# A change to a kernel

A Trainium2 kernel in Tile. Each change is traced through the code before it is run; then its result is given, and at the end why.

## The inputs

From the reference program:

~~~python
D_MODEL = 1024
BATCH = 1
SEQ = 1024
DEPTH = 1
HEAD_DIM = 64
SB_HEADS = 8
SB_WIDTH = SB_HEADS * HEAD_DIM
CONV_GROUPS = 4
CONV_WIDTH_CH = CONV_GROUPS * HEAD_DIM
MEM_HEADS = 4
MEM_WIDTH = MEM_HEADS * HEAD_DIM
MIX_WIDTH = SB_WIDTH + CONV_WIDTH_CH + MEM_WIDTH
N_MEM = 256
CONV_K = 3
SB_BLOCK = 128
EPS = 1e-6
SPLIT_POINTS = [
    SB_WIDTH,
    2 * SB_WIDTH,
    3 * SB_WIDTH,
    3 * SB_WIDTH + CONV_WIDTH_CH,
    3 * SB_WIDTH + 2 * CONV_WIDTH_CH,
    3 * SB_WIDTH + 3 * CONV_WIDTH_CH,
    3 * SB_WIDTH + 3 * CONV_WIDTH_CH + MEM_WIDTH,
]
PROJ_WIDTH = 3 * SB_WIDTH + 3 * CONV_WIDTH_CH + MEM_WIDTH + MIX_WIDTH
kernel_name = "hymba_sbattn_shortconv_memxattn"
_first_inputs = setup_inputs
_narrow_inputs = setup_inputs
~~~

The reference program's inputs, by name, type and shape:

~~~text
x: float32 [1, 1024, 1024]
mem: float32 [1, 256, 1024]
g_in: float32 [1, 1024]
w_in: float32 [1, 1024, 3584]
conv_w: float32 [1, 3, 256]
conv_b: float32 [1, 256]
g_mem: float32 [1, 1024]
w_mem_kv: float32 [1, 1024, 512]
g_sb_out: float32 [1, 512]
g_conv_out: float32 [1, 256]
g_mem_out: float32 [1, 256]
w_out: float32 [1, 1024, 1024]
g_final: float32 [1024]
~~~

## The kernel

This version passes the check below. Parts that the changes do not touch are left out, as marked.

~~~python
from contextlib import ExitStack
import heapq
import numpy as np
import concourse.bass as bass
import concourse.tile as tile
from concourse import mybir
from concourse._compat import with_exitstack
F32 = mybir.dt.float32
F32R = mybir.dt.float32r
BF16 = mybir.dt.bfloat16
AF = mybir.ActivationFunctionType
ALU = mybir.AluOpType
AX = mybir.AxisListType
P = 128
T = 1024
D = 1024
KC = D // P
TB = T // P
NMEM = 256
EPS = 1e-6
QSCALE = 0.125
H = 512
WARM = 8
HALVES = (slice(0, H), slice(H, 2 * H))
class View:
    def __init__(self, tile, steps, shadow):
        self.tile, self.steps, self.shadow = tile, steps, shadow
    @property
    def shape(self):
        return self.shadow.shape
    def _with(self, step, shadow):
        return View(self.tile, self.steps + [step], shadow)
    def __getitem__(self, i):
        return self._with(lambda ap: ap[i], self.shadow[i])
# ... lines 35 to 46 stand in the diff
        return self._with(lambda ap: ap.unsqueeze(n), self.shadow)
    def broadcast_to(self, shape):
        return self._with(lambda ap: ap.broadcast_to(shape), self.shadow)
    def real(self):
        ap = self.tile.real()
# ... lines 52 to 74 stand in the diff
        if self.made is None:
            kw = {"bufs": self.pool.tags[self.tag]} if self.tag in self.pool.tags else {}
            self.made = self.pool.pool.tile(self.size, self.dt, tag=self.tag, name=self.name, **kw)
        return self.made
class Pool:
    def __init__(self, plan, name, tags, **kw):
        self.plan, self.tags, self.psum = plan, tags, "space" in kw
# ... lines 82 to 93 stand in the diff
    def __init__(self, plan, names):
# ... lines 95 to 102 stand in the diff
class Plan:
    def __init__(self, ctx, tc):
        self.ctx, self.tc, self.nc = ctx, tc, tc.nc
        self.slots, self.uid, self.ops, self.prio = {}, 0, [], 0.0
        for e in ("tensor", "vector", "scalar", "gpsimd", "sync"):
            setattr(self, e, Engine(self, (e,)))
        self.either = Engine(self, ("vector", "gpsimd"))
    def record(self, engines, call, args, kw):
        o = Op()
# ... lines 112 to 136 stand in the diff
            if kw["stop"]:
                outs[0].tile.closed = o.n
        o.tiles = list({id(v.tile): v.tile for v in ins + outs}.values())
# ... lines 140 to 171 stand in the diff
        free = dict(self.slots)
        held = {}
# ... lines 174 to 180 stand in the diff
            for e in o.engines:
                ready[e].append(o)
        for o in self.ops:
            if not o.left:
                arm(o, 0.0)
# ... lines 186 to 200 stand in the diff
            if not fits:
                return None
            if e == "scalar":
# ... lines 204 to 207 left out
        while done < len(self.ops):
            for e in ready:
                while idle[e] <= now:
                    o = pick(e)
                    if o is None:
                        break
                    cost = o.cost[e]
# ... lines 215 to 250 stand in the diff
        order = self.lay_out()
        def real(x):
            return x.real() if isinstance(x, View) else x
# ... lines 254 to 258 left out
def hymba_kernel(ctx, tc, xT, xr, wp, wv, memT, memr, wmem, cols, eye, wout, gfin, out):
    PSUM = bass.MemoryType.PSUM
    nc = Plan(ctx, tc)
# ... lines 262 to 270 stand in the diff
    dram.psum = False
    row = dram.tile([TB, P], F32, "row")
    def bank(tag):
# ... lines 274 to 281 stand in the diff
        return ap.bitcast(F32)
    col = one([P, 32], F32, "col")
    gin = lambda k: col[:, k : k + 1]
    gmem = lambda k: col[:, 8 + k : 9 + k]
# ... lines 286 to 292 stand in the diff
    ones = one([P, 2], F32R, "ones")
    onesf = one([P, 2], F32, "onesf")
    rstd, rq, nrq, sums = (one([P, TB], F32, n) for n in ("rstd", "rq", "nrq", "sums"))
    rb = one([P, T], F32, "rb")
    rstdm = one([P, 2], F32, "rstdm")
    rg = one([P, 3, TB], F32, "rg")
    sumsm = one([P, 2, 2], F32, "sumsm")
    gsum = [one([P, TB], F32, f"gsum{g}") for g in range(3)]
    ssf = one([P, TB, 4], F32, "ssf")
# ... lines 302 to 346 stand in the diff
    nc.sync.dma_start(out=ident, in_=eye)
    inv_rms(rstd, sums, TB, D)
    nc.sync.dma_start(out=row.rearrange("j p -> p j"), in_=rstd)
# ... lines 350 to 378 stand in the diff
        ps = [bank("pj"), bank("pj")]
        steps = [(i, k) for i in range(2) for k in range(KC)]
        if both:
            steps = [(i, k) for k in range(KC) for i in range(2)]
        for i, k in steps:
            hf = HALVES[i]
            for a, (ww, xx) in enumerate(((wh, xh), (wh, xl), (wl, xh))):
                first = k == 0 and a == 0
                nc.tensor.matmul(ps[i], lhsT=ww[:, k, :], rhs=xx[k][:, hf], start=first,
                                 stop=(k == KC - 1 and a == 2), prio=FILL + fills[0] + (0 if both else 0.4 * i),
                                 after=after if first else ())
            if k == KC - 1:
                keep, nc.prio = nc.prio, EVAC + fills[0]
# ... lines 392 to 414 stand in the diff
            nc.tensor.transpose(tr[:, i * P : (i + 1) * P], blk, ident)
        wh = att.tile([P, H], F32R, "wth")
        wl = att.tile([P, H], F32R, "wtl")
# ... lines 418 to 421 left out
    def put_y(y, av, a, t0):
        own, oth = (slice(0, 64), slice(64, 128)) if a == 0 else (slice(64, 128), slice(0, 64))
        for c in range(0, av.shape[1], 256):
            tmp = small.tile([P, 256], F32, "avt")
            nc.scalar.copy(tmp[own], av[oth, c : c + 256])
            o = nc.vector.tensor_tensor(y[own, t0 + c : t0 + c + 256], av[own, c : c + 256], tmp[own], op=ALU.add)
        return o
    def scores(st, sp, b):
# ... lines 430 to 436 stand in the diff
            z = bank("z")
            m0 = c0 if c1 - c0 >= 256 else c1 - 256
            for s, qq in enumerate((st["q"], st["qs"])):
# ... lines 440 to 463 stand in the diff
            wh, wl = transposed([blk(sgs[0], j + 1), blk(sgs[1], j + 1), blk(sgs[0], j)] + ([blk(sgs[1], j)] if g else []))
            for jj, c in ((1, slice(0, 256)), (0, slice(256, H if g else 256 + P))):
                for n, w in enumerate((wh, wl)):
                    nc.tensor.matmul(av[:, 0 : c.stop - c.start], lhsT=key(j + jj), rhs=w[:, c],
                                     start=(g == 0 and jj == 1 and n == 0),
# ... lines 469 to 487 stand in the diff
            o = apply(sgs, sp, p, a)
        return o
    def mem_head(h, qf, mk, mv):
        unit[0] += 1
# ... lines 492 to 498 stand in the diff
            sm = small.tile([P, 4], F32, "sm")
            e = att.tile([P, 4, NMEM], F32, "sg0", "e")
            for t2 in range(2):
                z = bank("z")
                z3 = z.rearrange("p (t m) -> p t m", m=NMEM)
                two = slice(2 * t2, 2 * t2 + 2)
                t = 4 * tq + 2 * t2
                for u in range(2):
                    for s, qq in enumerate((q, qs)):
                        nc.tensor.matmul(z3[:, u], lhsT=qq[:, (t + u) * P : (t + u + 1) * P],
                                         rhs=mk[:, h, :], start=(s == 0), stop=(s == 1))
                nc.vector.tensor_reduce(mx[:, two], z3, axis=AX.X, op=ALU.max)
# ... lines 511 to 520 stand in the diff
                w2 = transposed([e[:, b, mb * P : (mb + 1) * P] for b in range(4)])
                for a, w in enumerate(w2):
# ... lines 523 to 571 stand in the diff
        def evac_c(ps, hf):
            c1.append(stage())
            nc.vector.tensor_tensor(c1[-1], ps, rb[:, hf], op=ALU.mult)
# ... lines 575 to 583 left out
        for n, hf in enumerate(HALVES):
# ... lines 585 to 596 left out
    def mem_kv():
        fills[0] += 1
        nc.prio = EVAC + 40
        for j in range(2):
            for n, hf in enumerate(HALVES):
                xs = stage()
                nc.sync.dma_start(out=xs, in_=memr[j][:, hf])
# ... lines 604 to 609 stand in the diff
            nc.prio = SPLIT + fills[0]
            ms = stage([P, 2, NMEM])
            nc.sync.dma_start(out=ms, in_=memT[k2])
# ... lines 613 to 618 left out
            wh, wl = load_w(wmem[k2], [P, 2, H])
            nc.prio = FILL + fills[0]
            for m in range(2):
                for kk in range(2):
                    for a, (ww, mm) in enumerate(((wh, mh), (wl, mh), (wh, ml))):
# ... lines 624 to 631 stand in the diff
            nc.scalar.activation(mkf[m], acc[m][:, 0:NMEM], AF.Copy, scale=rstdm[:, m : m + 1])
            src = acc[m][:, NMEM:H].rearrange("p (h d) -> p h d", d=64)
# ... lines 634 to 640 stand in the diff
                                    mkf[m][:, c * P : (c + 1) * P], ident)
        for c in range(2):
            for a in range(2):
                head_stacks(mk[:, 2 * c + a], tr[:, c * NMEM : (c + 1) * NMEM], a)
        return mk, mv
    last = {}
# ... lines 647 to 690 stand in the diff
        lo = xpool.tile([P, D], F32R, "X", "wol")
        raw = RAW[n][0].tile([P, D], F32, RAW[n][1], "wor")
        nc.sync.dma_start(out=raw, in_=wout[c])
        for hf in HALVES:
            nc.scalar.copy(hi[:, hf], raw[:, hf])
            nc.either.tensor_tensor(lo[:, hf], raw[:, hf], f(hi[:, hf]), op=ALU.subtract)
        woh[c], wol[c] = hi, lo
# ... lines 698 to 711 stand in the diff
            todo = [(0, 0, H), (0, H, D), (1, 0, H), (1, H, D), (2, 0, H), (2, H, H + 256), (2, H + 256, D)]
        sj = ssf[:, j]
        for n, c0, c1 in todo:
            g, cs, tag = groups[n]
            ps = bank("av" if c0 > H else tag)
            pc = slice(0, c1 - c0)
            for c in cs:
                for a, (yy, ww) in enumerate(((yh, woh), (yh, wol), (yl, woh))):
                    nc.tensor.matmul(ps[:, pc], lhsT=yy[:, c, :], rhs=ww[c][:, c0:c1],
                                     start=(c == cs[0] and a == 0), stop=(c == cs[-1] and a == 2))
# ... lines 722 to 728 stand in the diff
                    nc.vector.tensor_tensor(acc[:, 0:H], acc[:, 0:H], gf[:, 0:H], op=ALU.mult)
        total = sj[:, 1:2]
        nc.vector.scalar_tensor_tensor(total, sj[:, 0:1], D * EPS, sj[:, 2:3], op0=ALU.add, op1=ALU.add)
# ... lines 732 to 737 left out
        for hf in HALVES:
            nc.sync.dma_start(out=out[j][:, hf], in_=acc[:, hf])
    nc.emit()
def kernel(**inputs):
# ... lines 742 to 747 left out
    w_in = a["w_in"][0]
    starts = list(range(0, 1024, 128)) + list(range(1536, 3584, 128))
    w_tiles = [w_in[:, s : s + 128].reshape(KC, P, P).transpose(1, 0, 2) for s in starts]
    def column(v):
        return np.asarray(v).reshape(-1, P).T
    conv_w = a["conv_w"][0]
    cols = np.concatenate(
# ... lines 755 to 757 left out
        + [column(a["conv_b"][0])], axis=1)
    arrays = {
# ... lines 760 to 766 stand in the diff
        "cols": cols,
        "eye": np.eye(P, dtype=np.float32),
# ... lines 769 to 773 left out
    args = [nc.dram_tensor(k, v.shape, mybir.dt.from_np(v.dtype), kind="ExternalInput").ap()
            for k, v in arrays.items()]
# ... lines 776 to 781 left out
~~~

## The check

Each version is built for the chip and then run in the instruction-level simulator with its race detector on. The run must end, and the outputs must be finite and agree with the reference within bounds. A version can fail by a data race, a semaphore race, a deadlock, NaN or inf, wrong values, a read of memory that it has not written, or a refusal by the build. The simulator fills memory that was never written with NaN and refuses most reads of bytes that still belong to an earlier tile. Tile gives a tile its slot at its first write; tiles of one tag take their slots in the order in which the code first writes them, while other ready work may be reordered; a deadlock over slots is found when the kernel is built.

## Change 1, to the kernel above

~~~diff
--- before.py
+++ after.py
@@ -35,12 +35,29 @@
     def bitcast(self, dt):
         return self._with(lambda ap: ap.bitcast(dt), self.shadow)
     def rearrange(self, what, **sizes):
-        s = self.shadow
-        if what == "p (h d) -> p h d":
-            s = s.reshape(s.shape[0], s.shape[1] // sizes["d"], sizes["d"])
-        elif what == "p (t m) -> p t m":
-            s = s.reshape(s.shape[0], s.shape[1] // sizes["m"], sizes["m"])
+        s, shape = self.shadow, []
+        for n, part in zip(self.shadow.shape, self.groups(what.split("->")[0])):
+            known = [sizes.get(x) for x in part]
+            rest = n // int(np.prod([k for k in known if k]))
+            shape += [k or rest for k in known]
+        s = s.view()
+        if "dram" not in self.tile.tag and self.tile.dt is not None and what != "j p -> p j" and "->" in what:
+            s.shape = shape
         return self._with(lambda ap: ap.rearrange(what, **sizes), s)
+    @staticmethod
+    def groups(side):
+        out, inside = [], None
+        for x in side.replace("(", " ( ").replace(")", " ) ").split():
+            if x == "(":
+                inside = []
+            elif x == ")":
+                out.append(inside)
+                inside = None
+            elif inside is None:
+                out.append([x])
+            else:
+                inside.append(x)
+        return out
     def partition_broadcast(self, n):
         return self._with(lambda ap: ap.partition_broadcast(n), self.shadow)
     def unsqueeze(self, n):
@@ -52,23 +69,31 @@
         for step in self.steps:
             ap = step(ap)
         return ap
-    def region(self):
-        s, base = self.shadow, self.tile.base
-        at = s.__array_interface__["data"][0] - base.__array_interface__["data"][0]
+    def regions(self):
+        base = self.tile.base
+        at = self.shadow.__array_interface__["data"][0] - base.__array_interface__["data"][0]
         width = base.strides[0]
-        r0, c0 = divmod(at, width)
-        rows = cols = 0
-        for n, st in zip(s.shape, s.strides):
+        dims = [(n, st) for n, st in zip(self.shadow.shape, self.shadow.strides) if n > 1]
+        starts, rows, cols = [at], 0, 0
+        dims.sort(key=lambda d: d[1])
+        for n, st in dims:
             if st >= width:
                 rows += (n - 1) * (st // width)
+            elif st <= cols + 1:
+                cols += (n - 1) * st
             else:
-                cols += (n - 1) * st
-        return r0, r0 + rows + 1, c0, c0 + cols + 1
+                starts = [x + i * st for x in starts for i in range(n)]
+        out = []
+        for x in starts:
+            r0, c0 = divmod(x, width)
+            out.append((r0, r0 + rows + 1, c0, c0 + cols + 1))
+        return out
 class Buffer(View):
     def __init__(self, pool, shape, dt, tag, name):
         self.pool, self.size, self.dt, self.tag, self.name = pool, list(shape), dt, tag, name
         self.base = np.lib.stride_tricks.as_strided(
             np.zeros(1, np.int8), shape, [int(np.prod(shape[n + 1:])) for n in range(len(shape))])
+        self.loose = False
         self.made, self.users, self.accesses, self.closed = None, 0, [], None
         super().__init__(self, [], self.base)
     def real(self):
@@ -82,12 +107,14 @@
         self.pool = plan.ctx.enter_context(plan.tc.tile_pool(name=name, bufs=1, **kw))
         for t, n in tags.items():
             plan.slots[t] = n
-    def tile(self, shape, dt, tag, name=None):
+    def tile(self, shape, dt, tag, name=None, loose=False):
         self.plan.uid += 1
-        return Buffer(self, shape, dt, tag, f"{name or tag}_{self.plan.uid}")
+        b = Buffer(self, shape, dt, tag, f"{name or tag}_{self.plan.uid}")
+        b.loose = loose
+        return b
 class Op:
     __slots__ = ("n", "engines", "call", "args", "kw", "prio", "needs", "then", "left", "tiles", "ready",
-                 "table", "start", "engine", "nbytes", "cost")
+                 "table", "start", "engine", "nbytes", "cost", "port", "at")
 def views(args, kw):
     return [x for x in (*args, *kw.values()) if isinstance(x, View)]
 class Engine:
@@ -95,8 +122,8 @@
         self.plan, self.names = plan, names
     def __getattr__(self, call):
         return lambda *args, **kw: self.plan.record(self.names, call, args, kw)
-COST = {"vector": (0.13, 0.00108), "scalar": (0.17, 0.00084), "gpsimd": (0.3, 0.0023)}
-LAG = {"tensor": 0.22, "vector": 0.1, "scalar": 0.1, "gpsimd": 0.12}
+LAG = {"tensor": 0.22, "vector": 0.06, "scalar": 0.06, "gpsimd": 0.06, "sync": 0.0}
+SLACK = 0.3
 TABLES = {AF.Sigmoid: 1, AF.Exp: 2}
 TABLE_LOAD = 1.3
 PATIENCE = 6.0
@@ -112,25 +139,26 @@
         o.n, o.engines, o.call, o.prio = len(self.ops), engines, call, kw.pop("prio", self.prio)
         after = kw.pop("after", ())
         o.args, o.kw, o.ready, o.start = args, kw, 0.0, None
-        outs = [kw[k] for k in ("out", "accum_out") if k in kw]
-        if "out" not in kw:
-            outs.append(args[0])
+        outs = [kw["out"] if "out" in kw else args[0]]
+        if "accum_out" in kw:
+            outs.append(kw["accum_out"])
         o.nbytes = int(np.prod(next(x for x in (*outs, *views(args, kw)) if isinstance(x, View)).shape)) * 4
         outs = [x for x in outs if isinstance(x, View)]
         ins = [x for x in views(args, kw) if not any(x is y for y in outs)]
         needs = {a.n for a in after}
         for v, writes in [(x, False) for x in ins] + [(x, True) for x in outs]:
-            r = (0, P, 0, 1 << 30) if v.tile.pool.psum and engines != ("tensor",) else v.region()
-            keep = []
-            for q, n, wrote in v.tile.accesses:
-                hit = q[0] < r[1] and r[0] < q[1] and q[2] < r[3] and r[2] < q[3]
-                if hit and (writes or wrote) and n != o.n:
-                    needs.add(n)
-                    if writes and r[0] <= q[0] and q[1] <= r[1] and r[2] <= q[2] and q[3] <= r[3]:
-                        continue
-                keep.append((q, n, wrote))
-            keep.append((r, o.n, writes))
-            v.tile.accesses = keep
+            whole = v.tile.pool.psum and engines != ("tensor",)
+            for r in [(0, P, 0, 1 << 30)] if whole else v.regions():
+                keep = []
+                for q, n, wrote in v.tile.accesses:
+                    hit = q[0] < r[1] and r[0] < q[1] and q[2] < r[3] and r[2] < q[3]
+                    if hit and (writes or wrote) and n != o.n:
+                        needs.add(n)
+                        if writes and r[0] <= q[0] and q[1] <= r[1] and r[2] <= q[2] and q[3] <= r[3]:
+                            continue
+                    keep.append((q, n, wrote))
+                keep.append((r, o.n, writes))
+                v.tile.accesses = keep
         if call == "matmul":
             if kw["start"] and outs[0].tile.closed is not None:
                 needs.add(outs[0].tile.closed)
@@ -140,32 +168,34 @@
         for t in o.tiles:
             t.users += 1
         o.table = next((TABLES[x] for x in args if x in TABLES), None) if call == "activation" else None
-        o.needs, o.then, o.left = needs, [], len(needs)
+        o.needs, o.then, o.left, o.at = needs, [], len(needs), 0.0
         for n in needs:
             self.ops[n].then.append(o)
         width = int(np.prod(outs[0].shape[1:])) if outs else 0
+        inpsum = any(v.tile.pool.psum for v in ins)
+        o.port = False
         if call == "matmul":
-            o.cost = {"tensor": width * 0.00042 + 0.014}
-            if kw["rhs"].shape[-1] <= P:
-                o.cost = {"tensor": 0.1}
+            width = int(np.prod(kw["rhs"].shape[1:]))
+            o.cost = {"tensor": width * 0.00042 + 0.014 if width > P else 0.1}
         elif call == "transpose":
             o.cost = {"tensor": 0.089}
         elif call == "dma_start":
             o.cost = {engines[0]: 0.06}
+        elif call == "memset":
+            o.cost = {e: 0.1 + 0.0011 * width for e in engines}
         else:
-            o.cost = {e: COST[e][0] + COST[e][1] * width for e in engines}
+            pointers = sum(isinstance(kw.get(k), View) for k in ("scale", "bias"))
+            wide = max([width] + [int(np.prod(v.shape[1:])) for v in ins]) if call == "tensor_reduce" else width
+            o.cost = {"vector": 0.16 + 0.00105 * wide, "gpsimd": 0.18 + 0.00218 * wide,
+                      "scalar": 0.18 + 0.00086 * wide + (0.09 if pointers else 0) + (0.2 if "accum_out" in kw else 0)}
             if call == "tensor_tensor_scan":
-                o.cost = {"vector": 0.42 + 0.0023 * width}
-            elif call == "memset":
-                o.cost = {e: 0.1 + 0.0011 * width for e in engines}
-            elif call == "tensor_reduce":
-                o.cost = {"vector": 0.13 + 0.00108 * 512}
-            elif call in ("tensor_tensor", "scalar_tensor_tensor") and not any(v.tile.pool.psum for v in ins):
-                o.cost = {e: c * (1.15 if e == "vector" else 1.0) for e, c in o.cost.items()}
-            if "accum_out" in kw:
-                o.cost["scalar"] += 0.19
-            o.cost = {e: c + 0.09 * sum(isinstance(kw.get(k), View) for k in ("scale", "bias")) if e == "scalar" else c
-                      for e, c in o.cost.items()}
+                o.cost = {"vector": 0.16 + 0.00208 * width}
+            elif call == "scalar_tensor_tensor":
+                o.cost = {e: c + 0.06 for e, c in o.cost.items()}
+            elif kw.get("op") == ALU.pow:
+                o.cost["gpsimd"] = 0.8 + 0.12 * width
+            o.port = engines[0] in ("vector", "gpsimd") and len(ins) > 1 and not inpsum
+        o.cost = {e: o.cost[e] for e in engines}
         self.ops.append(o)
         return o
     def lay_out(self):
@@ -174,7 +204,7 @@
         ready = {e: [] for e in ("tensor", "vector", "scalar", "gpsimd", "sync")}
         idle = dict.fromkeys(ready, 0.0)
         events, table, wire = [], None, 0.0
-        done, now = 0, 0.0
+        done, now, port = 0, 0.0, {"vector": 0.0, "gpsimd": 0.0}
         order = []
         def arm(o, t):
             o.ready = t
@@ -186,15 +216,15 @@
         turn, nth, given = {}, {}, {}
         for o in self.ops:
             for t in o.tiles:
-                if t not in nth:
+                if t not in nth and not t.loose:
                     nth[t] = turn.get(t.tag, 0)
                     turn[t.tag] = nth[t] + 1
         def room(o):
             want = {}
             for t in o.tiles:
                 if t not in held:
-                    want.setdefault(t.tag, []).append(nth[t])
-            return all(free.get(t, 1 << 30) >= len(n) and max(n) < given.get(t, 0) + len(n) for t, n in want.items())
+                    want.setdefault(t.tag, []).append(nth.get(t, -1))
+            return all(free.get(t, 1 << 30) >= len(n) and max(n) < given.get(t, 0) + sum(x >= 0 for x in n) for t, n in want.items())
         def pick(e):
             fits = [o for o in ready[e] if o.start is None and room(o)]
             ready[e] = [o for o in ready[e] if o.start is None]
@@ -215,36 +245,52 @@
                     if e == "scalar" and o.table not in (None, table):
                         cost += TABLE_LOAD
                         table = o.table
+                    begin = now
+                    if o.port:
+                        other = port["gpsimd" if e == "vector" else "vector"]
+                        begin = max(now, other)
+                        port[e] = begin + cost
                     o.start, o.engine = now, e
                     order.append(o)
                     for t in o.tiles:
                         if t not in held:
                             held[t] = True
                             free[t.tag] = free.get(t.tag, 1 << 30) - 1
-                            given[t.tag] = given.get(t.tag, 0) + 1
-                    idle[e] = now + cost
+                            given[t.tag] = given.get(t.tag, 0) + (0 if t.loose else 1)
+                    idle[e] = begin + cost
                     if o.call == "dma_start":
                         wire = max(wire, now + 0.3) + o.nbytes / 380e3
                         end = wire + 1.8
                     else:
-                        end = now + cost + LAG[e]
-                    heapq.heappush(events, (end, o.n, o))
-                    heapq.heappush(events, (idle[e], -1, None))
+                        end = begin + cost
+                    heapq.heappush(events, (end, 1, o.n, o))
+                    heapq.heappush(events, (idle[e], 0, 0, None))
             assert events, [(o.engines, o.call, [t.name for t in o.tiles]) for o in self.ops if o.start is None][:8]
             now = events[0][0]
             while events and events[0][0] <= now:
-                _, _, o = heapq.heappop(events)
+                _, kind, _, o = heapq.heappop(events)
                 if o is None:
                     continue
+                if kind == 2:
+                    arm(o, now)
+                    continue
+                if kind == 3:
+                    for t in o.tiles:
+                        t.users -= 1
+                        if not t.users:
+                            free[t.tag] += 1
+                    continue
                 done += 1
+                heapq.heappush(events, (now + LAG[o.engine] + SLACK, 3, o.n, o))
                 for q in o.then:
                     q.left -= 1
+                    if q.engines != (o.engine,):
+                        q.at = max(q.at, now + LAG[o.engine] + (SLACK if q.engines[0] == "tensor" else 0.0))
                     if not q.left:
-                        arm(q, now)
-                for t in o.tiles:
-                    t.users -= 1
-                    if not t.users:
-                        free[t.tag] += 1
+                        if q.at > now:
+                            heapq.heappush(events, (q.at, 2, q.n, q))
+                        else:
+                            arm(q, now)
         self.length = now
         return order
     def emit(self):
@@ -262,9 +308,9 @@
     const = Pool(nc, "const", {})
     xpool = Pool(nc, "xpool", {"X": 16})
     wring = Pool(nc, "wring", {"wraw": 1, "whi": 2, "wlo": 2})
-    stg = Pool(nc, "stg", {"stg": 6})
-    vyp = Pool(nc, "vyp", {"s4": 10})
-    att = Pool(nc, "att", {"qk": 2, "q": 2, "qs": 2, "k": 2, "sg0": 2, "sg1": 2, "F": 3, "wth": 3, "wtl": 3})
+    stg = Pool(nc, "stg", {"stg": 4})
+    vyp = Pool(nc, "vyp", {"va": 1, "vb": 1, "y0": 1, "y1": 1})
+    att = Pool(nc, "att", {"qh": 1, "ql": 1, "kh": 1, "kl": 1, "q": 2, "qs": 2, "k": 2, "sg0": 2, "sg1": 2, "F": 2, "wth": 3, "wtl": 2})
     small = Pool(nc, "small", {"avt": 1, "mx": 2, "sm": 2, "part": 2})
     psum = Pool(nc, "psum", {"pj": 2, "z": 2, "tr": 2, "av": 2}, space=PSUM)
     dram = Pool(nc, "dram", {}, space=bass.MemoryType.DRAM)
@@ -274,8 +320,6 @@
         return psum.tile([P, H], F32, tag)
     def stage(shape=None, dt=F32):
         return stg.tile(shape or [P, H], dt, "stg")
-    def slot(shape, dt, name):
-        return vyp.tile(shape, dt, "s4", name)
     def one(shape, dt, name):
         return const.tile(shape, dt, name, name)
     def f(ap):
@@ -286,7 +330,7 @@
     gout = lambda c: col[:, 16 + c : 17 + c]
     cw = lambda cc, i: col[:, 24 + 3 * cc + i : 25 + 3 * cc + i]
     cb = lambda cc: col[:, 30 + cc : 31 + cc]
-    M = one([P, 642], BF16, "mask")
+    M = one([P, 640], BF16, "mask")
     ident = one([P, P], F32, "ident")
     nc.vector.memset(M, 0.0)
     nhalf = one([P, 8], F32, "nhalf")
@@ -302,45 +346,70 @@
     def inv_rms(dst, src, width, n):
         nc.vector.tensor_scalar(dst, src, 1.0 / n, EPS, op0=ALU.mult, op1=ALU.add)
         nc.gpsimd.tensor_tensor(dst, dst, nhalf[:, 0:width], op=ALU.pow)
-    vps = [bank("pj"), bank("pj"), bank("z"), bank("z"), bank("tr"), bank("tr"), bank("av"), bank("av")]
-    for _ in range(WARM):
-        nc.tensor.matmul(vps[7], lhsT=M[:, 0:P], rhs=M[:, 0:H], start=True, stop=True)
+    vps = [bank("tr"), bank("tr"), bank("av"), bank("av")]
+    for n in range(WARM):
+        nc.tensor.matmul(vps[n % 4], lhsT=M[:, 0:P], rhs=M[:, 0:H], start=n < 4, stop=False)
     nc.vector.memset(nhalf, -0.5)
     nc.vector.memset(onesf, 1.0)
     nc.vector.tensor_copy(ones, onesf)
     nc.sync.dma_start(out=col, in_=cols)
     warm = one([P, 2], F32, "warm")
     nc.scalar.copy(warm, onesf)
-    XTAGS = ("sg0", "qk", "qk", "q", "q", "qs", "qs", "sg0")
+    ATT, EVAC, SPLIT, FILL, POST = 1000.0, 300.0, 400.0, 5000.0, 20000.0
+    XTAGS = ("sg0", "sg0", "qh", "ql", "kh", "kl", "q", "qs")
     xh, xl = [], []
+    w0 = []
+    for pool, tag in ((wring, "wraw"), (att, "k")):
+        w0.append((pool.tile([P, KC, P], F32, tag, "w0"), wring.tile([P, KC, P], F32R, "whi"),
+                   wring.tile([P, KC, P], F32R, "wlo")))
+    ps0 = [[bank("pj"), bank("pj")], [bank("z"), bank("z")]]
     for k in range(KC):
         nc.prio = float(k)
         h = xpool.tile([P, T], F32R, "X", "xh")
         l = xpool.tile([P, T], F32R, "X", "xl")
-        ws, wh, wl = stage(), att.tile([P, H], F32R, "wth", "wsh"), att.tile([P, H], F32R, "wtl", "wsl")
         xs = att.tile([P, T], F32, XTAGS[k], "xs")
         parts = [slice(0, P), slice(P, 2 * P), slice(2 * P, H), slice(H, T)] if k == 0 else [slice(0, T)]
-        nc.sync.dma_start(out=ws, in_=wv[k])
+        if k % 2 == 0:
+            ws = stage([P, 2, 256])
+            wh, wl = att.tile([P, 2, 256], F32R, "wth", "wsh"), att.tile([P, 2, 256], F32R, "wtl", "wsl")
+            nc.sync.dma_start(out=ws, in_=wv[0, k // 2])
         for c in parts:
             nc.sync.dma_start(out=xs[:, c], in_=xT[k][:, c])
+        for n in range(2):
+            if k in (0, 2, 4):
+                c = slice(k, KC if k == 4 else k + 2)
+                nc.sync.dma_start(out=w0[n][0][:, c], in_=wp[4 * n][:, c])
         for n, c in enumerate(parts):
             nc.scalar.activation(h[:, c], xs[:, c], AF.Copy, scale=gin(k))
-            if n == 0:
+            if n == 0 and k % 2 == 0:
                 (nc.vector.tensor_copy if k == 0 else nc.scalar.copy)(wh, ws)
-                nc.gpsimd.tensor_tensor(wl, ws, f(wh), op=ALU.subtract)
+                nc.either.tensor_tensor(wl, ws, f(wh), op=ALU.subtract)
             nc.vector.scalar_tensor_tensor(l[:, c], xs[:, c], gin(k), f(h[:, c]), op0=ALU.mult, op1=ALU.subtract)
         xh.append(h)
         xl.append(l)
-        passes = [(a, j) for a in range(3) for j in range(TB)]
+        if k in (0, 2, 4):
+            for raw, hi, lo in w0:
+                c = slice(k, KC if k == 4 else k + 2)
+                nc.scalar.copy(hi[:, c], raw[:, c])
+                nc.either.tensor_tensor(lo[:, c], raw[:, c], f(hi[:, c]), op=ALU.subtract)
+        def block(j):
+            for a, (xx, ww) in enumerate(((h, wh), (h, wl), (l, wh))):
+                nc.tensor.matmul(vps[j // 2][:, (j % 2) * 256 : (j % 2 + 1) * 256], lhsT=xx[:, j * P : (j + 1) * P],
+                                 rhs=ww[:, k % 2, :], start=False,
+                                 stop=(k == KC - 1 and a == 2 and j % 2 == 1))
+        def column(n, i):
+            for a, (ww, xx) in enumerate(((w0[n][1], h), (w0[n][1], l), (w0[n][2], h))):
+                nc.tensor.matmul(ps0[n][i], lhsT=ww[:, k, :], rhs=xx[:, HALVES[i]], start=(k == 0 and a == 0),
+                                 stop=(k == KC - 1 and a == 2))
+        todo = [(block, j) for j in range(TB)] + [(column, n, i) for i in range(2) for n in range(2)]
         if k == KC - 1:
-            passes = [(a, j) for j in range(TB) for a in range(3)]
-        for a, j in passes:
-            xx, ww = ((h, wh), (h, wl), (l, wh))[a]
-            nc.tensor.matmul(vps[j], lhsT=xx[:, j * P : (j + 1) * P], rhs=ww,
-                             start=(k == 0 and a == 0), stop=(k == KC - 1 and a == 2))
+            todo = [(column, n, i) for n in (1, 0) for i in range(2)] + [(block, j) for j in range(TB)]
+        for t in todo:
+            t[0](*t[1:])
     nc.prio = 3.5
+    rows = vyp.tile([P, 4, T], F32, "vb", "rows")
     for j in range(TB):
-        xs = slot([P, T], F32, "xs")
+        xs = rows[:, j] if j < 4 else vyp.tile([P, T], F32, f"y{j % 2}", "xs")
         nc.sync.dma_start(out=xs, in_=xr[j])
         nc.scalar.activation(xs, xs, AF.Square, accum_out=sums[:, j : j + 1])
     nc.prio = 8.0
@@ -350,29 +419,44 @@
     nc.sync.dma_start(out=rb, in_=row.rearrange("j p -> (j p)").partition_broadcast(P))
     nc.vector.tensor_scalar(rq, rstd, QSCALE, None, op0=ALU.mult)
     nc.vector.tensor_scalar(nrq, rstd, -QSCALE, None, op0=ALU.mult)
-    nc.vector.tensor_copy(M[:, 1 : P + 1], ident)
-    nc.prio = 9.0
-    vh = [[slot([P, 4, 2, P], F32R, "vh") for _ in range(2)] for _ in range(4)]
-    for j in range(TB):
-        v3 = vps[j].rearrange("p (h d) -> p h d", d=64)
-        for p in range(4):
-            dst = vh[p][j // 4][:, j % 4]
-            src = v3[:, 2 * p : 2 * p + 2, :]
-            nc.scalar.activation(dst[:, :, 0:64], src, AF.Copy, scale=rstd[:, j : j + 1])
-            nc.vector.scalar_tensor_tensor(dst[:, :, 64:128], src, rstd[:, j : j + 1],
-                                           f(dst[:, :, 0:64]), op0=ALU.mult, op1=ALU.subtract)
-    ATT, EVAC, SPLIT, FILL, POST = 1000.0, 300.0, 400.0, 5000.0, 20000.0
+    nc.vector.tensor_copy(M[:, 0:P], ident)
+    vh = [vyp.tile([P, 4, T], F32R, t, "vh") for t in ("va", "vb")]
+    def put_v(ps, g, j):
+        src = ps[:, (j % 2) * 256 : (j % 2 + 1) * 256].rearrange("p (h d) -> p h d", d=64)
+        hi, lo = (vh[g][:, :, j * P + c : j * P + c + 64] for c in (0, 64))
+        nc.scalar.activation(hi, src, AF.Copy, scale=rstd[:, j : j + 1])
+        nc.vector.scalar_tensor_tensor(lo, src, rstd[:, j : j + 1], f(hi), op0=ALU.mult, op1=ALU.subtract)
+    def values(p, j, a):
+        return vh[p // 2][:, 2 * (p % 2) + a, j * P : (j + 1) * P]
     fills = [0]
     def load_w(src, shape):
         hi = wring.tile(shape, F32R, "whi")
         lo = wring.tile(shape, F32R, "wlo")
         raw = wring.tile(shape, F32, "wraw")
-        nc.sync.dma_start(out=raw, in_=src, prio=SPLIT + fills[0])
         n = shape[1] // 2
-        for c in (slice(0, n), slice(n, 2 * n)):
+        parts = [slice(0, n), slice(n, 2 * n)]
+        for c, x in zip(parts if isinstance(src, list) else [slice(0, 2 * n)], src if isinstance(src, list) else [src]):
+            nc.sync.dma_start(out=raw[:, c], in_=x, prio=SPLIT + fills[0])
+        for c in parts:
             nc.scalar.copy(hi[:, c], raw[:, c], prio=SPLIT + fills[0])
             nc.either.tensor_tensor(lo[:, c], raw[:, c], f(hi[:, c]), op=ALU.subtract, prio=SPLIT + fills[0])
         return hi, lo
+    def more_values():
+        fills[0] += 1
+        w = [load_w([wv[1, 2 * n], wv[1, 2 * n + 1]], [P, 4, 256]) for n in range(2)]
+        for jj in range(4):
+            ps = bank("pj")
+            for j in (2 * jj, 2 * jj + 1):
+                for k in range(KC):
+                    wh, wl = w[k // 4]
+                    for a, (xx, ww) in enumerate(((xh, wh), (xh, wl), (xl, wh))):
+                        nc.tensor.matmul(ps[:, (j % 2) * 256 : (j % 2 + 1) * 256], lhsT=xx[k][:, j * P : (j + 1) * P],
+                                         rhs=ww[:, k % 4, :], start=(k == 0 and a == 0), stop=(k == KC - 1 and a == 2),
+                                         prio=FILL + fills[0] + 0.1 * jj)
+            keep, nc.prio = nc.prio, EVAC + fills[0]
+            for j in (2 * jj, 2 * jj + 1):
+                put_v(ps, 1, j)
+            nc.prio = keep
     def proj(n, evac, after=(), both=False):
         fills[0] += 1
         wh, wl = load_w(wp[n], [P, KC, P])
@@ -392,23 +476,9 @@
                 evac(ps[i], hf)
                 nc.prio = keep
     def head_stacks(dst, src, a):
-        top, bot = slice(0, 64), slice(64, 128)
-        hs, ls = (top, bot) if a == 0 else (bot, top)
-        n = src.shape[1]
-        for c in range(0, n, H):
-            c = slice(c, min(n, c + H))
-            nc.scalar.copy(dst[hs, c], src[hs, c])
-            nc.vector.tensor_tensor(dst[ls, c], src[hs, c], f(dst[hs, c]), op=ALU.subtract)
-    def q_stacks(qf, a):
-        q = att.tile([P, T], F32R, "q")
-        qs = att.tile([P, T], F32R, "qs")
-        hs, ls = (slice(0, 64), slice(64, 128)) if a == 0 else (slice(64, 128), slice(0, 64))
-        for hf in HALVES:
-            nc.scalar.copy(q[hs, hf], qf[hs, hf])
-            nc.gpsimd.tensor_tensor(qs[hs, hf], qf[hs, hf], f(q[hs, hf]), op=ALU.subtract)
-        nc.sync.dma_start(out=f(q[ls]), in_=f(qs[hs]))
-        nc.sync.dma_start(out=f(qs[ls]), in_=f(q[hs]))
-        return q, qs
+        hs = (slice(0, 64), slice(64, 128))[a]
+        nc.scalar.copy(dst[0:64], src[hs])
+        nc.vector.tensor_tensor(dst[64:128], src[hs], f(dst[0:64]), op=ALU.subtract)
     def transposed(blocks):
         tr = bank("tr")
         for i, blk in enumerate(blocks):
@@ -430,7 +500,8 @@
         n, j0, i = T - 256 * sp, 256 * sp, 2 * sp + b
         lo = P * b
         sg = att.tile([P, T - 256 * (sp % 2)], F32, f"sg{sp % 2}")
-        prev = None
+        nc.gpsimd.memset(sg[:, lo : lo + 1], 0.0)
+        prev, states = 0.0, []
         for c0, c1 in ((lo, min(n, H)), (H, n)):
             if c1 <= c0:
                 continue
@@ -440,24 +511,22 @@
                 nc.tensor.matmul(z[:, 0 : c1 - m0], lhsT=qq[:, i * P : (i + 1) * P],
                                  rhs=st["k"][:, j0 + m0 : j0 + c1], start=(s == 0), stop=(s == 1))
             zz = z[:, c0 - m0 : c1 - m0]
-            w = c1 - c0
-            m = w + 1 if c1 < n else w
-            F = att.tile([P, H + 2], F32, "F")
-            nc.gpsimd.memset(F[:, 0:1], 0.0 if prev is None else 1.0)
-            nc.scalar.activation(F[:, 1:m], zz[:, 0 : m - 1], AF.Sigmoid, scale=nrq[:, i : i + 1])
-            nc.scalar.activation(sg[:, c0:c1], zz, AF.Sigmoid, scale=rq[:, i : i + 1])
-            if prev is None:
-                nc.vector.tensor_tensor_scan(F[:, 0:m], F[:, 0:m], M[:, 0:m], 0.0, ALU.mult, ALU.max)
-            else:
-                nc.vector.tensor_tensor_scan(F[:, 0:m], F[:, 0:m], M[:, 130 : 130 + m], prev[:, H - lo : H - lo + 1],
-                                             ALU.mult, ALU.max)
-            nc.either.tensor_tensor(sg[:, c0:c1], sg[:, c0:c1], F[:, 0:w], op=ALU.mult)
-            prev = F
+            first = 1 if c0 == lo else 0
+            nc.scalar.activation(sg[:, c0 + first : c1], zz[:, first:], AF.Sigmoid, scale=rq[:, i : i + 1])
+            w = c1 - c0 if c1 < n else c1 - c0 - 1
+            nc.scalar.activation(zz[:, 0:w], zz[:, 0:w], AF.Sigmoid, scale=nrq[:, i : i + 1])
+            F = att.tile([P, H], F32, "F")
+            m = 0 if c0 == lo else P
+            nc.vector.tensor_tensor_scan(F[:, 0:w], zz[:, 0:w], M[:, m : m + w], prev, ALU.mult, ALU.max)
+            states.append((slice(c0 + 1, c0 + 1 + w), F[:, 0:w]))
+            prev = F[:, w - 1 : w]
+        for c, s in states:
+            nc.either.tensor_tensor(sg[:, c], sg[:, c], s, op=ALU.mult)
         return sg
     def apply(sgs, sp, p, a):
         ng = (TB - 2 * sp) // 2
         blk = lambda s, jb: s[:, jb * P : (jb + 1) * P]
-        key = lambda j: vh[p][(2 * sp + j) // 4][:, (2 * sp + j) % 4, a, :]
+        key = lambda j: values(p, 2 * sp + j, a)
         av = bank("av")[:, 0:256]
         for g in range(ng):
             j = 2 * g
@@ -469,19 +538,25 @@
                                      stop=(g == ng - 1 and jj == 0 and n == 1))
         return put_y(ys[p], av, a, 256 * sp)
     ys = [None] * 8
+    group = [None, None]
     ended = {}
     unit = [0]
     def new_y(c):
-        ys[c] = slot([P, T], F32, "y")
+        for n, cs in ((0, (2, 3, 4, 5)), (1, (6, 7))):
+            if c in cs:
+                if group[n] is None:
+                    group[n] = vyp.tile([P, len(cs), T], F32, ("va", "vb")[n], "y")
+                ys[c] = group[n][:, c - cs[0]]
+        if c < 2:
+            ys[c] = vyp.tile([P, T], F32, f"y{c}", "y")
+    ROWS = (slice(0, 64), slice(64, 128))
     def sb_head(p, a, qf, kf):
         unit[0] += 1
         nc.prio = ATT + 10 * unit[0]
         if a == 0:
             new_y(p)
-        st = {}
-        st["q"], st["qs"] = q_stacks(qf, a)
-        st["k"] = att.tile([P, T], F32R, "k")
-        head_stacks(st["k"], kf, a)
+        (qh, ql), (kh, kl) = qf, kf
+        st = {"q": stacks("q", a, qh, ql), "k": stacks("k", a, kh, kl), "qs": stacks("qs", a, ql, qh)}
         for sp in range(4):
             nc.prio = ATT + 10 * unit[0] + sp
             sgs = [scores(st, sp, b) for b in range(2)]
@@ -492,7 +567,8 @@
         nc.prio = ATT + 10 * unit[0]
         if h % 2 == 0:
             new_y(6 + h // 2)
-        q, qs = q_stacks(qf, h % 2)
+        (qh, ql), a = qf, h % 2
+        q, qs = stacks("q", a, qh, ql), stacks("qs", a, ql, qh)
         for tq in range(2):
             nc.prio = ATT + 10 * unit[0] + tq
             mx = small.tile([P, 4], F32, "mx")
@@ -511,10 +587,10 @@
                 nc.vector.tensor_tensor(mx[:, two], mx[:, two], nrq[:, t : t + 2], op=ALU.mult)
                 for u in range(2):
                     c = slice(2 * t2 + u, 2 * t2 + u + 1)
-                    nc.scalar.activation(e[:, 2 * t2 + u], z3[:, u], AF.Exp, bias=mx[:, c],
+                    nc.scalar.activation(z3[:, u], z3[:, u], AF.Exp, bias=mx[:, c],
                                          scale=rq[:, t + u : t + u + 1], accum_out=sm[:, c])
                 nc.vector.reciprocal(sm[:, two], sm[:, two])
-                nc.gpsimd.tensor_tensor(e[:, two], e[:, two], sm[:, two].unsqueeze(2).broadcast_to([P, 2, NMEM]),
+                nc.vector.tensor_tensor(e[:, two], z3, sm[:, two].unsqueeze(2).broadcast_to([P, 2, NMEM]),
                                         op=ALU.mult)
             av = bank("av")
             for mb in range(2):
@@ -523,49 +599,58 @@
                     nc.tensor.matmul(av, lhsT=mv[:, mb, h, :], rhs=w, start=(mb == 0 and a == 0), stop=(mb == 1 and a == 1))
             o = put_y(ys[6 + h // 2], av, h % 2, H * tq)
         return o
-    def stats(pair, g, first):
+    summed = set()
+    def stats(c):
         keep, nc.prio = nc.prio, EVAC + 50
+        g = 0 if c < 4 else 1 if c < 6 else 2
         part = small.tile([P, TB], F32, "part")
         for n, hf in enumerate(HALVES):
-            s, s2 = stage(), stage()
-            nc.scalar.activation(s, ys[pair][:, hf], AF.Square)
-            nc.scalar.activation(s2, ys[pair + 1][:, hf], AF.Square)
-            nc.gpsimd.tensor_tensor(s, s, s2, op=ALU.add)
-            hi, lo = stage(dt=F32R), stage(dt=F32R)
+            s, hi, lo = stage(), stage(dt=F32R), stage(dt=F32R)
+            nc.scalar.activation(s, ys[c][:, hf], AF.Square)
             nc.scalar.copy(hi, s)
-            nc.gpsimd.tensor_tensor(lo, s, f(hi), op=ALU.subtract)
-            tr = bank("tr")
+            nc.either.tensor_tensor(lo, s, f(hi), op=ALU.subtract)
+            ps = psum.tile([P, H], F32, "z", loose=True)
             for b, w in enumerate((hi, lo)):
-                nc.tensor.matmul(tr[0:2, :], lhsT=ones, rhs=w, start=(b == 0), stop=(b == 1))
-            line = stage()
-            nc.vector.tensor_copy(line[0:1], tr[0:1])
+                nc.tensor.matmul(ps[0:2, :], lhsT=ones, rhs=w, start=(b == 0), stop=(b == 1))
+            nc.scalar.copy(s[0:1], ps[0:1])
+            line = s
             for j in range(4):
                 nc.sync.dma_start(out=part[:, 4 * n + j : 4 * n + j + 1], in_=line[0:1, j * P : (j + 1) * P])
-        if first:
+        if g not in summed:
+            summed.add(g)
             nc.vector.tensor_copy(gsum[g], part)
         else:
             nc.vector.tensor_tensor(gsum[g], gsum[g], part, op=ALU.add)
         nc.prio = keep
-    def evac_rb(dst):
+    def natural(names, scale):
+        hi, lo = (att.tile([P, T], F32R, t) for t in names)
         def evac(ps, hf):
-            nc.vector.tensor_tensor(dst[:, hf], ps, rb[:, hf], op=ALU.mult)
-        return evac
+            if scale:
+                nc.vector.tensor_tensor(ps, ps, rb[:, hf], op=ALU.mult)
+            nc.scalar.copy(hi[:, hf], ps)
+            nc.vector.tensor_tensor(lo[:, hf], ps, f(hi[:, hf]), op=ALU.subtract)
+        return (hi, lo), evac
     def q_proj(n):
-        dst = att.tile([P, T], F32, "qk")
-        proj(n, lambda ps, hf: nc.scalar.copy(dst[:, hf], ps))
-        return dst
+        out, evac = natural(("qh", "ql"), False)
+        proj(n, evac)
+        return out
     def k_proj(n):
-        dst = att.tile([P, T], F32, "qk")
-        proj(n, evac_rb(dst))
+        out, evac = natural(("kh", "kl"), True)
+        proj(n, evac)
+        return out
+    def stacks(tag, a, top, bottom):
+        dst = att.tile([P, T], F32R, tag)
+        hs = ROWS[a]
+        for rows, src in zip(ROWS, (top, bottom)):
+            nc.sync.dma_start(out=f(dst[rows]), in_=f(src[hs]), prio=EVAC)
         return dst
     def gate(c, after, both=False):
         def evac(ps, hf):
-            gz, sg = stage(), stage()
+            gz, y = stage(), ys[c][:, hf]
             nc.vector.tensor_tensor(gz, ps, rb[:, hf], op=ALU.mult)
-            nc.scalar.activation(sg, gz, AF.Sigmoid)
-            nc.gpsimd.tensor_tensor(gz, gz, sg, op=ALU.mult)
-            y = ys[c]
-            nc.vector.scalar_tensor_tensor(y[:, hf], y[:, hf], gout(c), gz, op0=ALU.mult, op1=ALU.mult)
+            nc.scalar.activation(ps, gz, AF.Sigmoid)
+            nc.either.tensor_tensor(gz, gz, y, op=ALU.mult)
+            nc.vector.scalar_tensor_tensor(y, ps, gout(c), gz, op0=ALU.mult, op1=ALU.mult)
         proj(16 + c, evac, after, both)
     def conv(cc):
         c1, cu = [], []
@@ -604,6 +689,8 @@
                 nc.scalar.activation(xs, xs, AF.Square, accum_out=sumsm[:, n, j : j + 1])
         nc.vector.tensor_tensor(sumsm[:, 0], sumsm[:, 0], sumsm[:, 1], op=ALU.add)
         inv_rms(rstdm, sumsm[:, 0], 2, D)
+        mk = att.tile([P, 4, NMEM], F32R, "kh", "mk")
+        mv = att.tile([P, 2, 4, P], F32R, "kl", "mv")
         acc = [bank("pj"), bank("pj")]
         for k2 in range(4):
             fills[0] += 1
@@ -624,8 +711,6 @@
                         nc.tensor.matmul(acc[m], lhsT=mm[:, kk, m * P : (m + 1) * P], rhs=ww[:, kk, :],
                                          start=(k2 == 0 and kk == 0 and a == 0), stop=(k2 == 3 and kk == 1 and a == 2))
         nc.prio = EVAC + 10
-        mk = slot([P, 4, NMEM], F32R, "mk")
-        mv = slot([P, 2, 4, P], F32R, "mv")
         mkf = []
         for m in range(2):
             mkf.append(stage([P, NMEM]))
@@ -634,7 +719,7 @@
             nc.scalar.activation(mv[:, m, :, 0:64], src, AF.Copy, scale=rstdm[:, m : m + 1])
             nc.vector.scalar_tensor_tensor(mv[:, m, :, 64:128], src, rstdm[:, m : m + 1],
                                            f(mv[:, m, :, 0:64]), op0=ALU.mult, op1=ALU.subtract)
-        tr = bank("tr")
+        tr = psum.tile([P, H], F32, "pj", loose=True)
         for c in range(2):
             for m in range(2):
                 nc.tensor.transpose(tr[:, c * NMEM + m * P : c * NMEM + (m + 1) * P],
@@ -647,44 +732,59 @@
     def pair(p, qf, kf):
         sb_head(p, 0, qf, kf)
         last[p] = sb_head(p, 1, qf, kf)
-    qk = [(q_proj(0), k_proj(4))]
-    pair(0, *qk[0])
-    qk.append((q_proj(1), k_proj(5)))
+    q, evac_q = natural(("qh", "ql"), False)
+    k, evac_k = natural(("kh", "kl"), True)
+    nc.prio = 8.5
+    for n, hf in enumerate(HALVES):
+        evac_k(ps0[1][n], hf)
+        evac_q(ps0[0][n], hf)
+    nc.prio = 9.0
+    for j in range(TB):
+        put_v(vps[j // 2], 0, j)
+    pair(0, q, k)
+    qk = [None, (q_proj(1), k_proj(5))]
+    more_values()
     pair(1, *qk[1])
-    qk.append((q_proj(2), k_proj(6)))
+    q = q_proj(2)
+    stats(0)
+    qk.append((q, k_proj(6)))
+    gate(0, (last[0],))
+    pair(2, *qk[2])
     conv(0)
-    pair(2, *qk[2])
-    qk.append((q_proj(3), k_proj(7)))
+    q = q_proj(3)
+    stats(1)
+    stats(4)
+    qk.append((q, k_proj(7)))
+    gate(1, (last[1],))
+    gate(4, ())
+    pair(3, *qk[3])
+    qm = [q_proj(14)]
     mk, mv = mem_kv()
-    stats(0, 0, True)
-    gate(0, (last[0],))
-    pair(3, *qk[3])
+    stats(2)
     conv(1)
-    qm = [q_proj(14)]
+    gate(2, (last[2],))
     mem_head(0, qm[0], mk, mv)
-    gate(1, (last[1],))
-    stats(2, 0, False)
     last[6] = mem_head(1, qm[0], mk, mv)
     qm.append(q_proj(15))
-    gate(2, (last[2],))
-    stats(4, 1, True)
+    stats(5)
+    stats(3)
+    gate(5, ())
     mem_head(2, qm[1], mk, mv)
-    gate(4, ())
-    gate(5, ())
     last[7] = mem_head(3, qm[1], mk, mv)
     gate(3, (last[3],))
-    stats(6, 2, True)
+    stats(6)
     gate(6, (last[6],))
-    gate(7, (last[7],), both=True)
+    stats(7)
+    gate(7, (), both=True)
     nc.prio = POST
     inv_rms(rg[:, 0], gsum[0], TB, 512)
     inv_rms(rg[:, 1], gsum[1], TB, 256)
     inv_rms(rg[:, 2], gsum[2], TB, 256)
-    gf = slot([P, D], F32, "gf")
+    gf = att.tile([P, D], F32, "kh", "gf")
     nc.sync.dma_start(out=gf, in_=gfin.partition_broadcast(P))
     order = [4, 5, 6, 7, 0, 1, 2, 3]
     woh, wol = [None] * 8, [None] * 8
-    RAW = [(att, "k"), (wring, "wraw"), (att, "k"), (wring, "whi"), (wring, "wlo"), (att, "k"), (wring, "wraw"), (att, "k")]
+    RAW = [(att, "k"), (wring, "wraw"), (att, "kl"), (att, "q"), (att, "k"), (wring, "whi"), (wring, "wlo"), (wring, "wraw")]
     for n, c in enumerate(order):
         nc.prio = POST + 0.01 * n
         hi = xpool.tile([P, D], F32R, "X", "woh")
@@ -698,14 +798,17 @@
     nc.vector.tensor_scalar(gf, gf, float(D) ** 0.5, None, op0=ALU.mult)
     for j in range(TB):
         nc.prio = POST + 1 + j
-        acc = att.tile([P, D], F32, ("sg0", "qk")[j % 2], "acc")
+        acc = att.tile([P, D], F32, ("sg0", "qh", "ql")[j % 3], "acc")
         nc.sync.dma_start(out=acc, in_=xr[j])
         yh = att.tile([P, 8, P], F32R, "q", "yh")
         yl = att.tile([P, 8, P], F32R, "qs", "yl")
-        for c in order:
-            src = ys[c][:, j * P : (j + 1) * P]
-            nc.scalar.copy(yh[:, c], src)
-            nc.vector.tensor_tensor(yl[:, c], src, f(yh[:, c]), op=ALU.subtract)
+        tok = slice(j * P, (j + 1) * P)
+        parts = [(c, c + 1, ys[c][:, tok].unsqueeze(1)) for c in order]
+        if j:
+            parts = [(2, 6, group[0][:, :, tok]), (6, 8, group[1][:, :, tok])] + parts[4:6]
+        for c0, c1, src in parts:
+            nc.scalar.copy(yh[:, c0:c1], src)
+            nc.vector.tensor_tensor(yl[:, c0:c1], src, f(yh[:, c0:c1]), op=ALU.subtract)
         groups = [(1, (4, 5), "pj"), (2, (6, 7), "z"), (0, (0, 1, 2, 3), "tr")]
         todo = [(g, H * hf, H * hf + H) for g in range(3) for hf in range(2)]
         if j == TB - 1:
@@ -722,7 +825,7 @@
             nc.vector.scalar_tensor_tensor(acc[:, c0:c1], ps[:, pc], rg[:, g, j : j + 1],
                                            acc[:, c0:c1], op0=ALU.mult, op1=ALU.add)
             if n == todo[-1][0]:
-                junk = att.tile([P, H + 2], F32, "F", "junk")
+                junk = att.tile([P, H], F32, "F", "junk")
                 nc.scalar.activation(junk[:, 0 : c1 - c0], acc[:, c0:c1], AF.Square,
                                      accum_out=sj[:, c0 // 256 : c0 // 256 + 1])
                 if c0 == 0:
@@ -760,7 +863,7 @@
         "xT": x.T.reshape(KC, P, T),
         "xr": x.reshape(TB, P, D),
         "wp": np.stack(w_tiles),
-        "wv": w_in[:, 1024:1536].reshape(KC, P, H),
+        "wv": w_in[:, 1024:1536].reshape(KC // 2, 2, P, 2, 256).transpose(3, 0, 2, 1, 4),
         "memT": mem.T.reshape(KC // 2, 2, P, NMEM).transpose(0, 2, 1, 3),
         "memr": mem.reshape(2, P, D),
         "wmem": a["w_mem_kv"][0].reshape(KC // 2, 2, P, H).transpose(0, 2, 1, 3),
~~~

### Trace

1. Hunks in order.
- `rearrange`, `regions`, `record`, `lay_out`: shadow shapes, multi-box overlap, new costs, `loose` tiles, delayed release events.
- Pools: `stg` 6→4; `vyp` becomes `va`, `vb`, `y0`, `y1`; `qk` becomes `qh`, `ql`, `kh`, `kl`; `F` 3→2; `wtl` 3→2.
- `M` is 640 wide, with `ident` at columns 0:128.
- Prologue: `vps` on 4 banks, `ps0` on `pj`/`z`, `w0`, `rows`.
- `put_v`, `values`, list-form `load_w`, `more_values`.
- `head_stacks`, `stacks`, `natural`.
- `scores`: the scan reads PSUM.
- `new_y` groups; `Exp` in place in PSUM; per-chunk `stats`; `gate`.
- `mk`, `mv`, `gf`, `RAW`, `acc` retagged; new call order; grouped `yh`/`yl`; `wv` relaid.

2. Planner code. Can `s.shape = shape` need a copy? `ps[:, 0:256]` goes from [128,256] to [128,4,64], a split of a unit-stride axis, so no copy. `"j p -> (j p)"` keeps [8,128]. `regions` on `vh[g][:, :, jP:jP+64]` sorts dims to (64,1), (4,1024), (128,4096): four boxes 64 wide over 128 rows, which is exact. Heap entries `(end, 1, o.n, o)` differ in `o.n`. Tied `(idle, 0, 0, None)` entries are equal tuples. `LAG` now has `"sync"`, which the kind-3 push needs for DMAs.

3. `vps` accumulation. Every `block` matmul has `start=False`: does it add onto stale data? Warm trips n=0..3 have `start=n < 4` on banks 0..3, write all 512 columns of 128 partitions, and both operands come from `M` after `nc.vector.memset(M, 0.0)`. Each bank then holds zeros with its bits set. The Trainium skill, "PSUM — Partial Sum Buffer", states that a matmul without the first flag adds where the bit is set. j=0 sums into bank 0 columns 0:256; j=7 into bank 3 columns 256:512. No later start touches these banks before `put_v`. `tensor_copy(M[:, 0:P], ident)` is a write after the warm reads, and `record` orders it.

4. `more_values`. Two groups share one `pj` bank, both with `start=(k == 0 and a == 0)`. The same page warns that a second start clears the bits of the whole bank. Is the even group still open then? Its `stop` sets `tile.closed`, and `if kw["start"] and outs[0].tile.closed is not None: needs.add(...)` places the odd start after it in `order`. Only bits are cleared, so columns 0:256 keep their sums for `put_v`. The lines of `emit` that pass `order` to Tile are left out.

5. Weight layout. `reshape(4,2,P,2,256)` is (k2,kk,p,g,c); the transpose gives (g,k2,p,kk,c). `wv[0, k//2][:, k%2]` is chunk k, heads 0..3. For g=1, `raw[:, 0:2]` and `raw[:, 2:4]` take `wv[1,2n]`, `wv[1,2n+1]`, so `w[k//4][:, k%4]` is chunk k (k=5: n=1, index 1). `w0` is loaded and split in slices 0:2, 2:4, 4:8 at k=0, 2, 4, each before `column` reads chunk k. `values(3, j, 1)` is `vh[1][:, 3]`, head 7 = 2·3+1.

6. Stacks. q=[qh;ql], qs=[ql;qh], k=[kh;kl]: q·k = hh+ll and qs·k = lh+hl, all four terms. `head_stacks` also puts hi on rows 0:64 for both heads, matching `mk`. Its subtract has one PSUM and one SBUF input, and so does `tensor_tensor(ps, ps, rb)`; both are legal on VectorE. Both halves of `dst` are written by the two DMAs before any matmul reads it.

7. Scan. state[c] = max(zz[c]·state, M[c]), with M[t,t]=1, multiplies `sg[c+1]`. So key t+1 gets 1, key t+2 gets σ(−z[t+1]), keys ≤ t get 0, as in the old shifted form.
- sp=0, b=0: chunk (0,512), w=512, covers `sg` 1:513; chunk (512,1024), w=511, mask `M[:, 128:639]` of zeros inside 640, covers 513:1024.
- sp=1, b=1: n=768, chunks (128,512) w=384 and (512,768) w=255, ending at 768, the `sg1` width.
- sp=3, b=1: one chunk (128,256), m0=0, w=127.
Column `lo` is set by the GpSimd memset in SBUF. Column 512 is written by the second chunk (`first=0`) before the `states` loop. The `sg` sigmoid reads `zz` before the in-place one, a recorded WAR. Two `F` tiles and two `z` banks are live at most, against 2 slots each.

8. Memory head, `stats`, `gate`. The `Exp` writes fp32 to PSUM; the multiply moved to VectorE, which may read PSUM. `gate` yields σ(gz)·gout·(gz·y), the old product, and its `either` op has SBUF operands only. Each `stats(c)` comes before `gate(c)` in the code for c = 0, 1, 4, 2, 5, 3, 6, 7, so the read precedes the overwrite; `gate(7, ())` is held by that same region dependence. `summed` copies on the first chunk of each group (0, 4, 6).

9. Single-slot tags, followed for a cycle.
- `va`: `vh[0]` (pairs 0, 1), then `group[0]`, first written in pair 2.
- `vb`: `rows`, `vh[1]` (pairs 2, 3), `group[1]`.
- `kh`/`kl`: `xs` k=4/5, four k projections, `mk`/`mv`, then `gf`/`wor`. Each is freed by `stacks` DMAs that wait only on earlier heads.
- `qh`/`ql`: `q_proj(14)` waits on pair 3's stacks, earlier work again.
- `whi`: both slots go to `w0`, later both to `more_values`, whose banks follow `k_proj(5)`.
Every wait points backward in code order.

10. Loose tiles. Could `conv(1)` take both `pj` banks ahead of `tr` while `mkf` holds two of four stages? The first transpose needs only `mkf[0]`, written before `acc[0]` is released, so it is armed no later than the release, at priority 310 against about 5000. The choosing lines of `pick` are left out. The loose `z` waits on `lo`, the third stage of its half; the other `z` slot keeps attention moving, and the next half's `hi` is behind `lo` in tag order. The number of stages `conv` holds, and how it allocates `ys[4]`, `ys[5]`, are in lines left out.

11. SBUF per partition. `vyp` 40 KiB before, 16+16+4+4 = 40 after. `stg` 12→8. `att` about 64 before, 16+8+8+8+8+6+4+6+4 = 68 after. The net is about zero against a layout that fitted. PSUM stays at 8 banks.

12. Epilogue. For j>0, `parts` covers chunks 2:6, 6:8 and `parts[4:6]`, which are c=0, 1 in `order`: all eight. `group[0][:, c-2]` matches `yh[:, 2:6]`. `junk` needs at most 512 columns.

13. Weighing. No printed line shows a fault. The riskiest new access is the second start in a shared `pj` bank in `more_values`, closed by `needs.add(outs[0].tile.closed)`. Next come the four `stg` slots under `conv` and the loose tiles, which could stop the build but rest on lines left out. The forecast is a pass.

Verdict before the run: it passes the check (chance of passing: 68 in 100).

### Result

The version passed the check. It also gave the right result on a Trainium2 chip.

## Why change 1 passed

A near version read memory that it had not written, or went out of bounds:

~~~text
RuntimeError: Attempt to read data for sbuf tensor sg0_86_225 (id: 45) accessed memory that's potentially conflicting with
  - xs_37_93 (line 102, id: 11)
~~~

From that version to this one:

~~~diff
--- before.py
+++ after.py
@@ -502,5 +502,5 @@
         sg = att.tile([P, T - 256 * (sp % 2)], F32, f"sg{sp % 2}")
         nc.gpsimd.memset(sg[:, lo : lo + 1], 0.0)
-        prev = 0.0
+        prev, states = 0.0, []
         for c0, c1 in ((lo, min(n, H)), (H, n)):
             if c1 <= c0:
@@ -519,6 +519,8 @@
             m = 0 if c0 == lo else P
             nc.vector.tensor_tensor_scan(F[:, 0:w], zz[:, 0:w], M[:, m : m + w], prev, ALU.mult, ALU.max)
-            nc.either.tensor_tensor(sg[:, c0 + 1 : c0 + 1 + w], sg[:, c0 + 1 : c0 + 1 + w], F[:, 0:w], op=ALU.mult)
+            states.append((slice(c0 + 1, c0 + 1 + w), F[:, 0:w]))
             prev = F[:, w - 1 : w]
+        for c, s in states:
+            nc.either.tensor_tensor(sg[:, c], sg[:, c], s, op=ALU.mult)
         return sg
     def apply(sgs, sp, p, a):
~~~

The most fragile place is column 512 of `sg` in `scores`. The scan state is shifted by one key, so the first chunk multiplies `slice(c0 + 1, c0 + 1 + w)` with `w = c1 - c0` whenever `c1 < n`. For sp=0, b=0 that is c0=0, w=512, columns 1:513. The first sigmoid writes only columns 1:512. Column 512 is written by the second chunk's sigmoid, where `first` is 0. The same holds for sp=1 (n=768). For sp=2 and sp=3 there is one chunk and no overlap.

The near version issued the multiply inside the loop, before the second sigmoid in code order, so column 512 was read before this tile had written it. The message names `sg0_86_225` in conflict with `xs_37_93`; `XTAGS` gives the first two `xs` tiles the tag `"sg0"`, so the bytes still belonged to an `xs` tile. The message gives no column, but of the columns 1:513 that the multiply reads, only column 512 had no earlier write in this tile. The second sigmoid would also overwrite the product, leaving that key without its state factor (not run).

The rule comes from the code and the message: dependencies follow code order, so every byte that such a multiply reads from its tile needs its write recorded before its read. `for c, s in states:` after both chunks does that, and the two `F` tiles fit the two slots of `"F": 2`.

The trace in hindsight. The forecast was right. Step 7 decided it: "Column 512 is written by the second chunk (`first=0`) before the `states` loop", the very read that broke the near version. Its ranges recount correctly (1:513, 513:1024, mask 128:639). Step 13 ranked the second start in `more_values` as the riskiest access instead. One sentence of step 9 is false as written: of the `kh`/`kl` tiles, only the four k projections are freed by `stacks` DMAs. The `xs` tiles are freed by the split into `h` and `l`, and `mk`/`mv` by the matmuls of `mem_head`. Those readers also stand earlier in code order than the next tile of the tag, so the conclusion held. Steps 4 and 10 rested on left-out lines of `emit`, `pick` and `conv`; step 11 used a rough earlier total for `att`. The result settles these: the build found no slot deadlock with four `stg` slots and the loose tiles, the space fitted, and the shared `pj` bank gave right values on the chip.

To carry over. When a chunked loop applies a result at an offset (`c0 + 1`), compute the last column each chunk reads and check that the instruction writing it stands earlier in code order. If the next chunk writes that column, the read has to follow that write.
